# A change to a kernel

A Trainium2 kernel in Tile for eight cores. Each change is traced through the code before it is run; then its result is given, and at the end why.

## The inputs

From the reference program:

~~~python
D_MODEL = 1024
BATCH = 1
SEQ = 1024
DEPTH = 1
DEC_BATCH = 1
DEC_SEQ = 2048
PAST_LEN = 128
MIX_WIDTH = 2 * D_MODEL
W_A = MIX_WIDTH // 2
W_B = MIX_WIDTH - W_A
CHUNK = 128
A_HEADS = 4
A_HEAD_DIM = W_A // A_HEADS
B_GROUP_CH = 16
B_GROUPS = W_B // B_GROUP_CH
B_STATE = 64
N_DIR = 2
PROJ_COLS = 3 * W_A + 2 * W_B
EPS = 1e-6
DT_MIN = 1e-3
DT_MAX = 1e-1
kernel_name = "hymba_gmlp_s5_bidir_encoder"
_drawn_inputs = setup_float32
def setup_float32(seed: int = 0) -> dict:
    key = jax.random.key(0)
    ks = jax.random.split(key, 24)
    f32 = jnp.float32
    x_prompt = jax.random.normal(ks[0], (BATCH, SEQ, D_MODEL), f32)
    x_sample = jax.random.normal(ks[1], (DEC_BATCH, DEC_SEQ, D_MODEL), f32)
    norm_g = 1.0 + 0.05 * jax.random.normal(ks[2], (DEPTH, D_MODEL), f32)
    w_in = jax.random.normal(ks[3], (DEPTH, D_MODEL, PROJ_COLS), f32) * D_MODEL ** -0.5
    ln_g = 1.0 + 0.05 * jax.random.normal(ks[4], (DEPTH, W_A), f32)
    ln_b = 0.02 * jax.random.normal(ks[5], (DEPTH, W_A), f32)
    w_s = jax.random.normal(ks[6], (DEPTH, A_HEADS, CHUNK, CHUNK), f32) * CHUNK ** -0.5
    b_s = 1.0 + 0.1 * jax.random.normal(ks[7], (DEPTH, A_HEADS, CHUNK), f32)
    shp = (DEPTH, N_DIR, B_GROUPS, B_STATE)
    lam_re = -0.5 + 0.01 * jax.random.normal(ks[8], shp, f32)
    lam_im = math.pi * jnp.arange(B_STATE, dtype=f32) + 0.01 * jax.random.normal(ks[9], shp, f32)
    log_dt = jax.random.uniform(ks[10], (DEPTH, N_DIR, B_GROUPS), f32,
                                math.log(DT_MIN), math.log(DT_MAX))
    bshp = (DEPTH, N_DIR, B_GROUPS, B_STATE, B_GROUP_CH)
    b_re = jax.random.normal(ks[11], bshp, f32) * (2 * B_GROUP_CH) ** -0.5
    b_im = jax.random.normal(ks[12], bshp, f32) * (2 * B_GROUP_CH) ** -0.5
    cshp = (DEPTH, N_DIR, B_GROUPS, B_GROUP_CH, B_STATE)
    c_re = jax.random.normal(ks[13], cshp, f32) * (2 * B_STATE) ** -0.5
    c_im = jax.random.normal(ks[14], cshp, f32) * (2 * B_STATE) ** -0.5
    d_skip = jax.random.normal(ks[15], (DEPTH, W_B), f32)
    w_glu = jax.random.normal(ks[16], (DEPTH, W_B, W_B), f32) * W_B ** -0.5
    b_glu = 0.02 * jax.random.normal(ks[17], (DEPTH, W_B), f32)
    w_out = jax.random.normal(ks[18], (DEPTH, MIX_WIDTH, D_MODEL), f32) * MIX_WIDTH ** -0.5
    final_g = 1.0 + 0.05 * jax.random.normal(ks[19], (D_MODEL,), f32)
    return {"x_prompt": x_prompt, "x_sample": x_sample, "norm_g": norm_g, "w_in": w_in,
            "ln_g": ln_g, "ln_b": ln_b, "w_s": w_s, "b_s": b_s,
            "lam_re": lam_re, "lam_im": lam_im, "log_dt": log_dt,
            "b_re": b_re, "b_im": b_im, "c_re": c_re, "c_im": c_im,
            "d_skip": d_skip, "w_glu": w_glu, "b_glu": b_glu, "w_out": w_out,
            "final_g": final_g}
def setup_float32(seed=0):
    import zlib
    import numpy as np
    out = dict(_drawn_inputs(seed))
    spreads = {}
    factors = {'ln_g': 4.592,
     'ln_b': 8.0,
     'lam_re': 64.0,
     'lam_im': 38.792,
     'log_dt': 39.864,
     'b_re': 55.056,
     'b_im': 55.0,
     'c_re': 55.032,
     'c_im': 55.112,
     'b_glu': 64.0,
     'b_s': 3.395,
     'w_glu': 2.717}
    for name, (base, spread) in spreads.items():
        noise = np.random.default_rng([zlib.crc32(name.encode()), seed]).standard_normal(out[name].shape)
        drawn = base * np.exp(spread * noise) if base else spread * noise
        out[name] = __import__('jax').numpy.asarray(drawn.astype(out[name].dtype))
    for name, factor in factors.items():
        out[name] = (out[name] * factor).astype(out[name].dtype)
    return out
def setup_inputs():
    return {k: jnp.asarray(v).astype(jnp.bfloat16) for k, v in setup_float32(0).items()}
~~~

## The kernel

This version passes the check below.

~~~python
import math
from concourse import bass, mybir
from concourse.masks import make_identity
from concourse.kernels.custom_comms.mesh import tile_mesh_einops_device
from concourse.kernels.custom_comms.operand import DstId, remote_transfer
from concourse.libnrt import PhysicalAddress, get_dma_mask_from_physical, logical_to_physical_core_id
BF = mybir.dt.bfloat16
F32 = mybir.dt.float32
ACT = mybir.ActivationFunctionType
ALU = mybir.AluOpType
AX = mybir.AxisListType
GROUPS = [list(range(8))]
ALL = ("core_a", "core_b", "hbm")
EPS = 1e-6
MAGIC = 12582912.0
def input_shard_spec():
    return {
        "x_prompt": (None, ALL, None),
        "x_sample": (None, ALL, None),
        "lam_re": (None, None, ALL, None),
        "lam_im": (None, None, ALL, None),
        "log_dt": (None, None, ALL),
        "b_re": (None, None, ALL, None, None),
        "b_im": (None, None, ALL, None, None),
        "c_re": (None, None, ALL, None, None),
        "c_im": (None, None, ALL, None, None),
        "d_skip": (None, ALL),
    }
def kernel(tc, ins, outs):
    ET = mybir.EngineType
    with tc.manual_schedule(engines={ET.PE, ET.Activation, ET.SP, ET.Pool, ET.DVE}):
        build(tc, ins, outs)
def build(tc, ins, outs):
    nc = tc.nc
    P = 128
    V, G, S = nc.vector, nc.gpsimd, nc.scalar
    from contextlib import ExitStack
    with ExitStack() as es:
        wp = es.enter_context(tc.sbuf_pool(name="w", bufs=1))
        sp = es.enter_context(tc.sbuf_pool(name="s", bufs=1))
        rot = es.enter_context(tc.sbuf_pool(name="rot", bufs=2))
        ps = es.enter_context(tc.psum_pool(name="ps", bufs=1))
        dr = es.enter_context(tc.tile_pool(name="dr", bufs=1, space=bass.MemoryType.DRAM))
        def st(shape, dt=BF, name=None):
            return sp.tile(shape, dt, name=name)
        def s8(name, w=8):
            return st([P, w], F32, name=name)
        def tt(o, a, b, op, e=V):
            e.tensor_tensor(o, a, b, op=op)
        def psum(tag, shape, dt=F32, bufs=1):
            return ps.tile(shape, dt, name=tag, tag=tag, bufs=bufs)
        w_in = ins["w_in"][0, :, :].rearrange("(k p) c -> p k c", p=P)
        def load_w(name, src, c0, tag, pieces=2, e=nc.sync):
            t = wp.tile([P, 8, 1024], BF, name=name, tag=tag)
            n = 1024 // pieces
            for i in range(pieces):
                e.dma_start(out=t[:, :, n * i : n * i + n], in_=src[:, :, c0 + n * i : c0 + n * i + n])
            return t
        x_sb = sp.tile([P, 3, 1024], BF, name="x_sb", tag="XS")
        S.dma_start(out=x_sb[:, 0, :], in_=ins["x_prompt"][0, :, :])
        w_x = wp.tile([P, 8, 1024], BF, name="w_x", tag="wA")
        vec = st([64, P], name="vec")
        vec2 = vec[32:48, :]
        cnat = st([P, 2, P], name="cnat")
        bnat = st([P, 2, 8, 16], name="bnat")
        wsn = sp.tile([P, 4, P], BF, name="wsn", tag="WSN")
        ldt = st([8, 2], name="ldt")
        fg_b = st([P, 1024], name="fg_b")
        nc.sync.dma_start(out=vec[0:8, :], in_=ins["norm_g"][0, :].rearrange("(k p) -> k p", p=P))
        nc.sync.dma_start(out=ldt[:], in_=ins["log_dt"][:, :, :].rearrange("o d (r g) -> (o d r) g", g=2))
        nc.sync.dma_start(out=x_sb[:, 1, :], in_=ins["x_sample"][0, 0:P, :])
        for k in range(2):
            nc.sync.dma_start(
                out=w_x[:, 4 * k : 4 * k + 4, 0:512], in_=w_in[:, 4 * k : 4 * k + 4, 3072:3584]
            )
            if k == 0:
                for i, n in enumerate(["lam_re", "lam_im"]):
                    nc.sync.dma_start(
                        out=vec[8 + 8 * i : 16 + 8 * i, :],
                        in_=ins[n][:, :, :, :].rearrange("o d (r g) p -> (o d r) (g p)", g=2),
                    )
        nc.sync.dma_start(out=x_sb[:, 2, :], in_=ins["x_sample"][0, P : 2 * P, :])
        nc.sync.dma_start(out=w_x[:, :, 512:1024], in_=w_in[:, :, 3584:4096])
        for i, n in enumerate(["b_re", "b_im"]):
            nc.sync.dma_start(
                out=bnat[:, i, :, :],
                in_=ins[n][:, :, :, :, :].rearrange("o d (r g) p c -> (g p) (o d r) c", g=2),
            )
        for i, n in enumerate(["c_re", "c_im"]):
            src = ins[n][:, :, :, :, :].rearrange("o d (r g) c p -> (o d r) c g p", g=2)
            for g in range(2):
                nc.sync.dma_start(out=cnat[:, i, 64 * g : 64 * g + 64], in_=src[:, :, g, :])
        w_z = load_w("w_z", w_in, 2048, "wB")
        w_v = wp.tile([P, 8, 1024], BF, name="w_v", tag="wC")
        ident = st([P, P], name="ident")
        make_identity(nc, ident[:])
        eps = st([P, 1], F32, name="eps")
        G.memset(eps[:], EPS)
        mhalf = st([P, 1], F32, name="mhalf")
        G.memset(mhalf[:], -0.5)
        kk = st([P, 8, 16], F32, name="kk")
        kidx = sp.tile([P, 256], F32, name="kidx", tag="KX")
        io = dict(channel_multiplier=0, allow_small_or_imprecise_dtypes=True)
        G.iota(kk[:, 0:4, 0:8], [[0, 4], [-1, 8]], base=7, **io)
        G.iota(kk[:, 4:8, 0:8], [[0, 4], [1, 8]], base=0, **io)
        G.iota(kk[:, 0:4, 8:16], [[0, 4], [1, 8]], base=1, **io)
        G.iota(kk[:, 4:8, 8:16], [[0, 4], [-1, 8]], base=8, **io)
        G.iota(kidx[:], [[1, 256]], base=0, **io)
        def rstd_of(dst, src, scale, bias, tag):
            t = rot.tile([P, 1], F32, name="rs_" + tag)
            V.tensor_scalar(t[:], src, scale, bias, op0=ALU.mult, op1=ALU.add)
            G.tensor_tensor(dst, t[:], mhalf[:], op=ALU.pow)
        hT = sp.tile([P, 8, 384], BF, name="hT", tag="T3")
        vt = st([P, 64], F32, name="vt")
        ng, lre, lim, ldT = vt[:, 0:8], vt[:, 8:16], vt[:, 16:24], vt[:, 56:64]
        bgl, dsk = vt[:, 32:40], vt[:, 40:41]
        def sq_x(j):
            ss = rot.tile([P, 1], F32, name="ss")
            junk = rot.tile([P, 1024], BF, name="junk", tag="ob", bufs=1)
            S.activation(junk[:], x_sb[:, j, :], ACT.Square, accum_out=ss[:])
            return ss
        def rs_x(ss):
            rs = rot.tile([P, 1], F32, name="rs")
            rstd_of(rs[:], ss[:], 1.0 / 1024, EPS, "x")
            return rs
        def nrm_x(j, rs):
            xn = rot.tile([P, 1024], BF, name="xn", tag="xn")
            V.tensor_scalar(xn[:], x_sb[:, j, :], rs[:], None, op0=ALU.mult)
            return xn
        def tr_x(j, xn):
            tp = psum("tp", [P, 8, P], BF) if j == 2 else psum("y", [P, 8, P], BF, bufs=2)
            for k in range(8):
                nc.tensor.transpose(tp[:, k, :], xn[:, k * P : (k + 1) * P], ident[:])
            return tp
        def ev_x(j, tp):
            n = 4 if j < 2 else 8
            m = 2 if j == 0 else n
            for k in range(0, n, m):
                V.tensor_tensor(
                    hT[:, k : k + m, j * P : (j + 1) * P], tp[:, k : k + m],
                    ng[:, k : k + m].unsqueeze(2).to_broadcast([P, m, P]), op=ALU.mult,
                )
            for k in range(n, 8):
                S.mul(hT[:, k, j * P : (j + 1) * P], tp[:, k], ng[:, k : k + 1])
        xb = sp.tile([P, 3, 1024], BF, name="xb", tag="T1")
        def x_b(i, j, mid=None):
            pt = psum("mm", [P, 512], bufs=3)
            for k in range(8):
                if k == 4 and mid:
                    mid()
                nc.tensor.matmul(
                    pt[:], hT[:, k, j * P : (j + 1) * P], w_x[:, k, 512 * i : 512 * i + 512],
                    start=k == 0, stop=k == 7,
                )
            return lambda: S.copy(xb[:, j, 512 * i : 512 * i + 512], pt[:])
        warm = psum("u", [P, P], F32, bufs=2)
        def warm_up(n):
            for i in range(n):
                nc.tensor.matmul(warm[:], ident[:], ident[:], start=True, stop=True)
        vps = psum("y", [P, 64], BF, bufs=2)
        warm_up(28)
        nc.tensor.transpose(vps[:, 0:8], vec[0:8, :], ident[0:8, 0:8])
        warm_up(16)
        ss0 = rot.tile([P, 2], F32, name="ss0")
        SQ = 640
        junk0 = rot.tile([P, 1024], BF, name="junk0", tag="xn")
        junk1 = rot.tile([P, 1024 - SQ], F32, name="junk1", tag="xn")
        S.activation(junk0[:, :SQ], x_sb[:, 0, :SQ], ACT.Square, accum_out=ss0[:, 0:1])
        V.tensor_tensor_reduce(
            junk1[:], x_sb[:, 0, SQ:], x_sb[:, 0, SQ:], 1.0 / 1024, EPS,
            op0=ALU.mult, op1=ALU.add, accum_out=ss0[:, 1:2],
        )
        ldx = st([8, P], name="ldx")
        V.tensor_copy(
            ldx[:].rearrange("x (g p) -> x g p", g=2), ldt[:].unsqueeze(2).to_broadcast([8, 2, 64])
        )
        V.tensor_copy(vt[:, 0:8], vps[:, 0:8])
        ms0 = rot.tile([P, 1], F32, name="ms0")
        V.scalar_tensor_tensor(ms0[:], ss0[:, 0:1], 1.0 / 1024, ss0[:, 1:2], op0=ALU.mult, op1=ALU.add)
        rs0 = rot.tile([P, 1], F32, name="rs0")
        G.tensor_tensor(rs0[:], ms0[:], mhalf[:], op=ALU.pow)
        ss1 = sq_x(1)
        mask16 = st([P, 16], F32, name="mask16")
        V.tensor_reduce(
            mask16[:], ident[:].rearrange("p (g c) -> p c g", c=16), axis=AX.X, op=ALU.add
        )
        xn0 = nrm_x(0, rs0)
        rs1 = rs_x(ss1)
        tpx = psum("tp", [P, 8, P], BF)
        for k in range(8):
            nc.tensor.transpose(tpx[:, k, :], xn0[:, k * P : (k + 1) * P], ident[:])
        nc.tensor.transpose(vps[:, 56:64], ldx[:], ident[0:8, 0:8])
        nc.tensor.transpose(vps[:, 0:24], vec[0:24, :], ident[0:24, 0:24])
        ev_x(0, tpx)
        V.tensor_copy(vt[:, 8:24], vps[:, 8:24])
        V.tensor_copy(vt[:, 56:64], vps[:, 56:64])
        xn1 = nrm_x(1, rs1)
        warm_up(4)
        dt_ = s8("dt_")
        S.activation(dt_[:], ldT, ACT.Exp)
        ss2_ = sq_x(2)
        tp1 = []
        pt00 = x_b(0, 0, lambda: tp1.append(tr_x(1, xn1)))
        bc = lambda a, n: a.unsqueeze(2).to_broadcast([P, 8, n])
        zr, ya, nf, fr_ = s8("zr"), s8("ya"), s8("nf"), s8("fr_")
        tt(zr[:], lre, dt_[:], ALU.mult)
        V.scalar_tensor_tensor(ya[:], lim, 1.0 / (2 * math.pi), dt_[:], op0=ALU.mult, op1=ALU.mult)
        V.tensor_scalar(nf[:], ya[:], MAGIC, None, op0=ALU.add)
        ev_x(1, tp1[0])
        rs2_ = rs_x(ss2_)
        V.scalar_tensor_tensor(fr_[:], nf[:], MAGIC, ya[:], op0=ALU.subtract, op1=ALU.subtract)
        V.tensor_scalar(fr_[:], fr_[:], -1.0, None, op0=ALU.mult)
        xn2 = nrm_x(2, rs2_)
        angk = st([P, 8, 17], F32, name="angk")
        magk = st([P, 8, 17], F32, name="magk")
        tt(magk[:, :, 0:16], kk[:], bc(zr[:], 16), ALU.mult)
        V.tensor_copy(magk[:, :, 16:17], zr[:].unsqueeze(2))
        rho, th = s8("rho"), s8("th")
        S.activation(th[:], zr[:], ACT.Tanh, scale=0.5)
        S.activation(rho[:], zr[:], ACT.Exp, scale=8.0)
        S.activation(magk[:], magk[:], ACT.Exp)
        dum = st([P, 1], F32, name="dum")
        S.activation(dum[:], mhalf[:], ACT.Silu)
        tt(angk[:, :, 0:16], kk[:], bc(fr_[:], 16), ALU.mult)
        V.tensor_copy(angk[:, :, 16:17], fr_[:].unsqueeze(2))
        pt00()
        n1k = st([P, 8, 17], F32, name="n1k")
        sk = st([P, 8, 17], F32, name="sk")
        ck = st([P, 8, 17], F32, name="ck")
        V.tensor_scalar(n1k[:], angk[:], MAGIC, None, op0=ALU.add)
        V.scalar_tensor_tensor(n1k[:], n1k[:], MAGIC, angk[:], op0=ALU.subtract, op1=ALU.subtract)
        x_b(0, 1)()
        tp2 = tr_x(2, xn2)
        ev_x(2, tp2)
        phi = s8("phi")
        V.tensor_scalar(phi[:], fr_[:], 8.0, None, op0=ALU.mult)
        V.tensor_scalar(nf[:], phi[:], MAGIC, None, op0=ALU.add)
        V.scalar_tensor_tensor(phi[:], nf[:], MAGIC, phi[:], op0=ALU.subtract, op1=ALU.subtract)
        V.tensor_scalar(phi[:, 0:4], phi[:, 0:4], -1.0, None, op0=ALU.mult)
        den, t8 = s8("den"), s8("t8")
        tt(den[:], lre, lre, ALU.mult)
        tt(t8[:], lim, lim, ALU.mult)
        tt(den[:], den[:], t8[:], ALU.add)
        V.reciprocal(den[:], den[:])
        S.activation(sk[:], n1k[:], ACT.Sin, scale=-6.2831845)
        S.activation(ck[:], n1k[:], ACT.Sin, scale=3.1415925)
        magic = st([P, 1], F32, name="magic")
        V.memset(magic[:], MAGIC)
        tabc = sp.tile([P, 8, 256], BF, name="tabc", tag="TC")
        tabs = sp.tile([P, 8, 256], BF, name="tabs", tag="TS")
        angt = sp.tile([P, 6, 256], F32, name="angt", tag="uT")
        angu = sp.tile([P, 2, 256], F32, name="angu", tag="yT0")
        angs = {d: angt[:, n] if n < 6 else angu[:, n - 6] for n, d in enumerate((0, 4, 1, 5, 2, 6, 3, 7))}
        rnd = {}
        def table_ang(d):
            S.mul(angs[d], kidx[:], phi[:, d : d + 1])
            rnd[d] = rot.tile([P, 256], F32, name="rnd", tag=("a1", "a2")[d // 4])
            S.activation(rnd[d][:], kidx[:], ACT.Identity, scale=phi[:, d : d + 1], bias=magic[:])
        def table_arg(d):
            V.scalar_tensor_tensor(angs[d], rnd[d][:], MAGIC, angs[d], op0=ALU.subtract, op1=ALU.subtract)
        def table_sin(d):
            S.activation(tabs[:, d, :], angs[d], ACT.Sin, scale=-6.2831845)
            S.activation(angs[d], angs[d], ACT.Sin, scale=3.1415925)
            S.activation(angs[d], angs[d], ACT.Square)
            if d % 4:
                table_cos(d, G)
        def table_cos(d, e):
            e.tensor_scalar(tabc[:, d, :], angs[d], -2.0, 1.0, op0=ALU.mult, op1=ALU.add)
        x_b(1, 0)()
        table_ang(0)
        cps = psum("y", [P, 2, P], BF, bufs=2)
        for i in range(2):
            nc.tensor.transpose(cps[:, i, :], cnat[:, i, :], ident[:])
        x_b(0, 2)()
        xall_p = dr.tile([1024, P], BF, name="xall_p")
        xall_s = dr.tile([2048, P], BF, name="xall_s")
        tile_mesh_einops_device(
            tc, xall_p[:], xb[:, 0, :], rearrange="R p (S c) -> S (R p) c", sizes={"S": 8},
            replica_groups=GROUPS, stream="xp",
        )
        table_ang(4)
        table_ang(1)
        xk = sp.tile([P, 3, 1024], BF, name="xk", tag="T2")
        tt(ck[:], ck[:], ck[:], ALU.mult)
        h2 = s8("h2")
        V.tensor_scalar(h2[:], ck[:, :, 16], 2.0, None, op0=ALU.mult)
        V.tensor_scalar(ck[:], ck[:], -2.0, 1.0, op0=ALU.mult, op1=ALU.add)
        pr = st([P, 8, 17], F32, name="pr")
        pi = st([P, 8, 17], F32, name="pi")
        tt(pr[:], magk[:], ck[:], ALU.mult)
        tt(pi[:], magk[:], sk[:], ALU.mult)
        npi = st([P, 8, 8], F32, name="npi")
        V.tensor_scalar(npi[:], pi[:, :, 8:16], -1.0, None, op0=ALU.mult)
        cT = st([P, 2, 8, 16], F32, name="cT")
        crn = st([P, 2, 8, 16], name="crn")
        V.tensor_copy(cT[:, 0].rearrange("p x c -> p (x c)"), cps[:, 0])
        V.tensor_scalar(cT[:, 1].rearrange("p x c -> p (x c)"), cps[:, 1], -1.0, None, op0=ALU.mult)
        V.tensor_copy(crn[:], cT[:])
        nr, ni, fr, fi = s8("nr"), pi[:, :, 16], s8("fr"), s8("fi")
        V.scalar_tensor_tensor(nr[:], magk[:, :, 16], 1.0, th[:], op0=ALU.add, op1=ALU.mult)
        tt(nr[:], nr[:], ck[:, :, 16], ALU.mult)
        tt(nr[:], nr[:], h2[:], ALU.subtract)
        tt(fr[:], nr[:], lre, ALU.mult)
        tt(t8[:], ni, lim, ALU.mult)
        tt(fr[:], fr[:], t8[:], ALU.add)
        tt(fr[:], fr[:], den[:], ALU.mult)
        tt(fi[:], ni, lre, ALU.mult)
        tt(t8[:], nr[:], lim, ALU.mult)
        tt(fi[:], fi[:], t8[:], ALU.subtract)
        tt(fi[:], fi[:], den[:], ALU.mult)
        bb = st([P, 2, 8, 16], F32, name="bb")
        tb = st([P, 8, 16], F32, name="tb")
        tt(bb[:, 0], bnat[:, 0], bc(fr[:], 16), ALU.mult)
        tt(tb[:], bnat[:, 1], bc(fi[:], 16), ALU.mult)
        tt(bb[:, 0], bb[:, 0], tb[:], ALU.subtract)
        tt(bb[:, 1], bnat[:, 1], bc(fr[:], 16), ALU.mult)
        tt(tb[:], bnat[:, 0], bc(fi[:], 16), ALU.mult)
        tt(bb[:, 1], bb[:, 1], tb[:], ALU.add)
        def outer(dst, a, b_, e, pair, halves, parts=(0, 1)):
            for h in halves:
                r = slice(4 * h, 4 * h + 4)
                ar_, ai_ = (t[:, r].unsqueeze(3).to_broadcast([P, 4, 8, 16]) for t in a)
                br_, bi_ = (b_[:, i, r].unsqueeze(2).to_broadcast([P, 4, 8, 16]) for i in range(2))
                for i in parts:
                    ta, tb2 = pair()
                    e.tensor_tensor(ta, ar_, (br_, bi_)[i], op=ALU.mult)
                    e.tensor_tensor(tb2, ai_, (bi_, br_)[i], op=ALU.mult)
                    e.tensor_tensor(dst[:, i, r], ta, tb2, op=(ALU.subtract, ALU.add)[i])
        win = sp.tile([P, 2, 8, 8, 16], BF, name="win", tag="W4")
        og = sp.tile([P, 2, 4, 8, 16], F32, name="og", tag="zbT")
        pair_v = lambda: [rot.tile([P, 4, 8, 16], F32, name="ov", tag="xr")[:] for _ in range(2)]
        pair_g = lambda: [og[:, 0], og[:, 1]]
        table_ang(5)
        table_arg(0)
        table_arg(4)
        wout = st([P, 2, 8, 8, 16], name="wout")
        outer(wout, (pr[:, :, 8:16], npi[:]), cT, G, pair_g, (0,))
        outer(win, (pr[:, :, 0:8], pi[:, :, 0:8]), bb, V, pair_v, (0, 1))
        bblk = st([P, 2, 8, 2, 16], name="bblk")
        x_b(1, 1)()
        table_ang(2)
        table_sin(0)
        x_b(1, 2)()
        table_ang(6)
        table_sin(4)
        for d in (1, 5):
            table_arg(d)
        def b_blk():
            G.memset(bblk[:], 0.0)
            for g in range(2):
                r = slice(64 * g, 64 * g + 64)
                G.tensor_copy(bblk[r, :, :, g, :], bb[r])
        tile_mesh_einops_device(
            tc, xall_s[:].rearrange("(r j p) c -> r j p c", r=8, j=2), xb[:, 1:3, :],
            rearrange="R p j (S c) -> S R j p c", sizes={"S": 8}, replica_groups=GROUPS, stream="xs",
        )
        nc.sync.dma_start(out=xk[:, 0, :], in_=xall_p[:].rearrange("(k s) c -> k (s c)", s=8))
        nc.sync.dma_start(out=w_v[:, :, 0:512], in_=w_in[:, :, 1024:1536])
        nc.sync.dma_start(out=xk[:, 1:3, :], in_=xall_s[:].rearrange("(t k s) c -> k t (s c)", t=2, s=8))
        w_zb = load_w("w_zb", w_in, 4096, "wA")
        nc.sync.dma_start(out=w_v[:, :, 512:1024], in_=w_in[:, :, 1536:2048])
        nc.sync.dma_start(out=vec2[8:9, :], in_=ins["d_skip"][:, :])
        nc.sync.dma_start(out=vec2[0:8, :], in_=ins["b_glu"][0, :].rearrange("(k p) -> k p", p=P))
        nc.sync.dma_start(out=wsn[:], in_=ins["w_s"][0, :, :, :].rearrange("h p q -> p h q"))
        lng_b = sp.tile([P, 1024], BF, name="lng_b", tag="W4")
        nc.sync.dma_start(out=lng_b[:], in_=ins["ln_g"][:, :].to_broadcast([P, 1024]))
        lnb2 = st([P, 1024], name="lnb2")
        rank2 = st([P, 4, P], name="rank2")
        G.memset(lnb2[:], 0.0)
        G.memset(lnb2[0:2, :], 1.0)
        G.memset(rank2[:], 0.0)
        nc.sync.dma_start(out=lnb2[0:1, :], in_=ins["ln_b"][:, :])
        nc.sync.dma_start(out=rank2[1:2], in_=ins["b_s"][:, :, :])
        nc.sync.dma_start(out=fg_b[:], in_=ins["final_g"][:].unsqueeze(0).to_broadcast([P, 1024]))
        PIECES = tuple((32 * m, 32, 256 * m) for m in range(4))
        for a, n, o in PIECES:
            w = 8 * n
            for g in range(P // n):
                nc.sync.dma_start(
                    out=x_sb[n * g : n * g + n, 2, o : o + w],
                    in_=ins["x_sample"][0, P + a : P + a + n, w * g : w * g + w],
                )
        fgh, pairs = {}, {}
        def load_pieces():
            t = sp.tile([P, 256], BF, name="fgh", tag="WSN")
            q = sp.tile([P, P], F32, name="pairs", tag="KX")
            fgh[32], pairs[32] = t, q[:]
            for g in range(4):
                nc.sync.dma_start(
                    out=t[32 * g : 32 * g + 32, :],
                    in_=ins["final_g"][256 * g : 256 * g + 256].unsqueeze(0).to_broadcast([32, 256]),
                )
            tt(q[:, 0:64], ident[:, 0:64], ident[:, 64:128], ALU.add, G)
            tt(q[:, 0:32], q[:, 0:32], q[:, 32:64], ALU.add, G)
            for g in range(1, 4):
                G.tensor_copy(q[:, 32 * g : 32 * g + 32], q[:, 0:32])
        ones = st([P, 1], name="ones")
        G.memset(ones[:], 1.0)
        def late_vec():
            vps2 = psum("y", [P, 32], BF, bufs=2)
            nc.tensor.transpose(vps2[:, 0:9], vec2[0:9, :], ident[32:41, 32:41])
            V.tensor_scalar(vt[:, 32:40], vps2[:, 0:8], 0.5, None, op0=ALU.mult)
            V.tensor_copy(vt[:, 40:41], vps2[:, 8:9])
        outer(wout, (pr[:, :, 8:16], npi[:]), cT, G, pair_g, (1,))
        hbt = sp.tile([P, 7296], BF, name="hbt", tag="HB")
        hb = hbt[:, 0:6272].rearrange("p (i d c) -> p i d c", i=2, d=8)
        G.memset(hb[:, :, 0:4, 1:2], 0.0)
        G.memset(hb[:, :, 0:4, 133:134], 0.0)
        G.memset(hb[:, :, 4:8, 130:131], 0.0)
        G.memset(hb[:, :, 4:8, 390:391], 0.0)
        winT = sp.tile([P, 2, 8, P], BF, name="winT", tag="winT")
        def win_T(i):
            wt = psum("y", [P, 8, P], BF, bufs=2)
            for d in range(8):
                nc.tensor.transpose(wt[:, d, :], win[:, i, d].rearrange("p s c -> p (s c)"), ident[:])
            S.copy(winT[:, i], wt[:])
        kdr = dr.tile([P, 240], BF, name="kdr")
        toep = hbt[:, 6272:7296].rearrange("p (g f) -> p g f", g=8)
        def lags():
            kps = psum("mm", [P, 240], bufs=3)
            for r in range(4):
                o = kps[32 * r : 32 * r + 32, :]
                lf = [bblk[:, i, r].rearrange("p g c -> p (g c)") for i in range(2)]
                lb = [bblk[:, i, 4 + r].rearrange("p g c -> p (g c)") for i in range(2)]
                first = True
                for i in range(2):
                    mm = [
                        (o[:, 0:112], lb[i], wout[:, i, 4 + r, 1:8, :].rearrange("p t c -> p (t c)")),
                        (o[:, 112:128], lb[i], crn[:, i, 4 + r, :]),
                        (o[:, 112:128], lf[i], crn[:, i, r, :]),
                        (o[:, 128:240], lf[i], wout[:, i, r, 0:7, :].rearrange("p t c -> p (t c)")),
                    ]
                    for n, (oo, l, rr) in enumerate(mm):
                        nc.tensor.matmul(
                            oo, l, rr, start=first, stop=i == 1 and n == 3,
                            skip_group_check=True, tile_position=(0, 32 * r),
                        )
                        first = False
            kall = st([P, 240], name="kall")
            V.tensor_copy(kall[:], kps[:])
            V.scalar_tensor_tensor(
                kall[:, 112:128], mask16[:], dsk, kps[:, 112:128], op0=ALU.mult, op1=ALU.add
            )
            nc.sync.dma_start(out=kdr[:], in_=kall[:])
            for s in range(8):
                nc.sync.dma_start(
                    out=toep[16 * s : 16 * s + 16, :, :],
                    in_=kdr[:, 16 * (7 - s) : 16 * (7 - s) + 128].rearrange("(g c) f -> c g f", c=16),
                )
        X8 = sp.tile([P, 8, 384], BF, name="X8", tag="X8")
        xgs = {}
        def x_g(t):
            xg = xgs[t] = rot.tile([P, 8, 8, 16], BF, name="xg", tag="xn")
            S.copy(xg[:], xk[:, t, :].rearrange("k (s g c) -> k g s c", s=8, c=16))
        def x_8(t):
            tp = psum("y", [P, 8, P], BF, bufs=2)
            xg = xgs[t]
            for g in range(8):
                nc.tensor.transpose(tp[:, g, :], xg[:, g].rearrange("k s c -> k (s c)"), ident[:])
            V.tensor_copy(X8[:, :, t * P : (t + 1) * P], tp[:])
        def scan(seq, r, before_h=None):
            k0, n, c0 = ((0, 128, 2), (128, 256, 134))[seq]
            ub = rot.tile([P, 2, 2, n], BF, name="ub", tag="ub", bufs=3)
            for d in range(2):
                dp = d * 4 + r
                up = psum("u", [P, 2, 256], bufs=2)
                for g in range(2):
                    for i in range(2):
                        nc.tensor.matmul(
                            up[64 * g : 64 * g + 64, i, 0:n],
                            winT[:, i, dp, 64 * g : 64 * g + 64],
                            X8[:, 2 * r + g, k0 : k0 + n],
                            start=i == 0, stop=i == 1, skip_group_check=True, tile_position=(0, 64 * g),
                        )
                S.copy(ub[:, :, d, :], up[:, :, 0:n])
            tc_, ts_ = (t[:].rearrange("p (d r) k -> p d r k", d=2)[:, :, r, 0:n] for t in (tabc, tabs))
            a1 = rot.tile([P, 2, n], BF, name="a1", tag="a1")
            a2 = rot.tile([P, 2, n], BF, name="a2", tag="a2")
            if seq == 0 and r == 0:
                table_cos(0, V)
                table_cos(4, V)
            gg = rot.tile([P, 2, 2, n], BF, name="up_", tag="up_")
            tt(a1[:], ub[:, 0], tc_, ALU.mult)
            tt(a2[:], ub[:, 1], ts_, ALU.mult)
            tt(gg[:, 0], a1[:], a2[:], ALU.add)
            tt(a1[:], ub[:, 1], tc_, ALU.mult)
            tt(a2[:], ub[:, 0], ts_, ALU.mult)
            tt(gg[:, 1], a1[:], a2[:], ALU.subtract)
            for i in range(2):
                for d in range(2):
                    dp = d * 4 + r
                    o = gg[:, i, d, :]
                    if d:
                        o = rev(o)
                    V.tensor_tensor_scan(
                        o, rho[:, dp : dp + 1].to_broadcast([P, n]), o, 0.0, op0=ALU.mult, op1=ALU.add
                    )
            if before_h:
                before_h()
            for i, op in ((0, ALU.subtract), (1, ALU.add)):
                b1 = rot.tile([P, 2, n], BF, name="b1", tag="b1")
                b2 = rot.tile([P, 2, n], BF, name="b2", tag="b2")
                tt(b1[:], gg[:, i], tc_, ALU.mult)
                tt(b2[:], gg[:, 1 - i], ts_, ALU.mult)
                hv = hb[:, i].rearrange("p (d r) k -> p d r k", d=2)[:, :, r, :]
                tt(hv[:, :, c0 : c0 + n], b1[:], b2[:], op, G)
        yks, yTs = {}, {}
        def y_out(t):
            yp = [psum("u" if t == 2 else "y", [P, 4, P], bufs=2) for _ in range(2)]
            for g in range(8):
                nc.tensor.matmul(
                    yp[g % 2][:, g // 2, :], X8[:, g, t * P : (t + 1) * P], toep[:, g, :],
                    start=g < 2, stop=False, skip_group_check=True,
                )
            c0 = 2 if t == 0 else 134 + (t - 1) * P
            for r in range(4):
                for d in range(2):
                    cc = c0 - 1 if d == 0 else c0 + 1
                    for i in range(2):
                        for g in range(2):
                            rows = slice(64 * g, 64 * g + 64)
                            nc.tensor.matmul(
                                yp[g][:, r, :], hb[rows, i, d * 4 + r, cc : cc + P],
                                wout[rows, i, d * 4 + r].rearrange("p t c -> p (t c)"),
                                start=False, stop=r == 3 and d == 1 and i == 1, skip_group_check=True,
                                tile_position=(64 * g, 0),
                            )
            yk = yks[t] = rot.tile([P, 8, P], BF, name="yk", tag="yk")
            yv = yk[:].rearrange("k t (r g c) -> k r g t c", g=2, c=16)
            for g in range(2):
                S.activation(
                    yv[:, :, g], yp[g][:].rearrange("k r (t c) -> k r t c", c=16), ACT.Gelu_apprx_tanh
                )
        def y_T(t):
            if t == 0:
                yTs[0] = sp.tile([P, 1, 1024], BF, name="yT0", tag="yT0")
            if t == 1:
                yTs[1] = sp.tile([P, 2, 1024], BF, name="yT1", tag="TC")
            yT = yTs[min(t, 1)]
            tp = psum("y", [P, 8, P], BF, bufs=2) if t == 2 else psum("tp", [P, 8, P], BF)
            for s in range(8):
                nc.tensor.transpose(tp[:, s, :], yks[t][:, s, :], ident[:])
            S.mul(yT[:, max(t - 1, 0), :].rearrange("c (k s) -> c k s", s=8), tp[:].rearrange("c s k -> c k s"), 0.5)
        gyall = sp.tile([P, 3072], BF, name="gyall", tag="T2")
        gyp = gyall[:, 0:1024].rearrange("p (s f) -> p s f", s=8)
        gys = gyall[:, 1024:3072].rearrange("p (s f) -> p s f", s=8)
        def send_y(seq):
            src = yTs[seq][:].rearrange("c t f -> c (t f)")
            tile_mesh_einops_device(
                tc, (gyp, gys)[seq][:], src.rearrange("c (s f) -> c s f", s=8),
                rearrange="R P S F -> S P R F", replica_groups=GROUPS, stream=f"y{seq}",
            )
        uT = sp.tile([P, 8, 384], BF, name="uT", tag="uT")
        zT = st([P, 8, 384], name="zT")
        zbT = st([P, 8, 384], name="zbT")
        def proj_T(w, c, func, dst):
            pt = psum("mm", [P, 384], bufs=3)
            for k in range(8):
                nc.tensor.matmul(pt[:], w[:, k, c * P : (c + 1) * P], hT[:, k, :], start=k == 0, stop=k == 7)
            S.activation(dst[:, c, :], pt[:], func)
        vn = sp.tile([P, 3, 1024], BF, name="vn", tag="T1")
        gvs = {}
        def proj_v(j, i):
            if i == 0:
                gvs[j] = (
                    rot.tile([P, 1024], F32, name="gv", tag="xr"), rot.tile([P, 2, 6], F32, name="bst")
                )
            gv, bst = gvs[j]
            pt = psum("mm", [P, 512], bufs=3)
            for k in range(8):
                nc.tensor.matmul(
                    pt[:], hT[:, k, j * P : (j + 1) * P], w_v[:, k, 512 * i : 512 * i + 512],
                    start=k == 0, stop=k == 7,
                )
            S.activation(gv[:, 512 * i : 512 * i + 512], pt[:], ACT.Gelu_apprx_tanh)
            V.bn_stats(bst[:, i, :], gv[:, 512 * i : 512 * i + 512])
            if i == 1:
                mv = rot.tile([P, 2], F32, name="mv")
                V.bn_aggr(mv[:], bst[:].rearrange("p a b -> p (a b)"))
                rv = rot.tile([P, 1], F32, name="rv")
                rstd_of(rv[:], mv[:, 1:2], 1.0, EPS, "v")
                nm = rot.tile([P, 1], F32, name="nm")
                V.tensor_scalar(nm[:], mv[:, 0:1], rv[:], -1.0, op0=ALU.mult, op1=ALU.mult)
                lns[j] = gv, rv, nm
        lns = {}
        def ln_v(j):
            gv, rv, nm = lns[j]
            S.activation(gv[:], gv[:], ACT.Identity, scale=rv[:], bias=nm[:])
            G.tensor_tensor(vn[:, j, :], gv[:], lng_b[:], op=ALU.mult)
        wsT = st([P, 4, P], name="wsT")
        def spatial():
            tp = psum("tp", [P, 4, P], BF)
            for h in range(4):
                nc.tensor.transpose(tp[:, h, :], wsn[:, h, :], ident[:])
            S.copy(wsT[:], tp[:])
        def row_sums():
            rsp = psum("mm", [1, 512], bufs=3)
            nc.tensor.matmul(rsp[:], ones[:], wsT[:].rearrange("p h q -> p (h q)"), start=True, stop=True)
            S.copy(rank2[0:1], rsp[:].rearrange("o (h q) -> o h q", h=4))
        svb = []
        def bias_table():
            t = sp.tile([P, 8, P], F32, name="svb", tag="winT")
            for h in range(2):
                pt = psum("mm", [P, 4, P], bufs=3)
                for n in range(4):
                    c = 4 * h + n
                    nc.tensor.matmul(
                        pt[:, n], lnb2[:, c * P : (c + 1) * P], rank2[:, c // 2],
                        start=n == 0, stop=n == 3, skip_group_check=True,
                    )
                S.copy(t[:, 4 * h : 4 * h + 4], pt[:])
            svb.append(t)
        def gmlp(c, j0, j1):
            n = j1 - j0
            sv = psum("mm", [P, n, P], bufs=3) if n == 1 else psum("u", [P, n, P], bufs=2)
            for j in range(n):
                nc.tensor.matmul(
                    sv[:, j], vn[:, j0 + j, c * P : (c + 1) * P], wsT[:, c // 2, :],
                    start=j == 0, stop=j == n - 1, skip_group_check=True,
                )
            cols = uT[:, c, j0 * P : j1 * P].rearrange("p (j q) -> p j q", j=n)
            t = rot.tile([P, n, P], F32, name="svt", tag="svt")
            tt(t[:], sv[:], svb[0][:, c].unsqueeze(1).to_broadcast([P, n, P]), ALU.add)
            tt(cols, t[:], cols, ALU.mult, V if n == 1 or c % 3 else G)
        ybT = sp.tile([P, 8, 384], BF, name="ybT", tag="T3")
        def glu(t):
            gy = gyp if t == 0 else gys[:, :, (t - 1) * P : t * P]
            sg = rot.tile([P, 8, P], F32, name="sg0", tag="xr")
            def gate(c0):
                r = slice(c0, c0 + 4)
                yb = ybT[:, r, t * P : (t + 1) * P]
                V.scalar_tensor_tensor(yb, sg[:, r], 1.0, gy[:, r, :], op0=ALU.add, op1=ALU.mult)
                tt(yb, yb, zbT[:, r, t * P : (t + 1) * P], ALU.mult)
            for c in range(8):
                pt = psum("mm", [P, P], bufs=3)
                for k in range(8):
                    nc.tensor.matmul(
                        pt[:], wl["g"][:, k, c * P : (c + 1) * P], gy[:, k, :], start=k == 0, stop=k == 7
                    )
                S.activation(sg[:, c], pt[:], ACT.Tanh, bias=bgl[:, c : c + 1])
                if c == 3:
                    gate(0)
            return lambda: gate(4)
        def write_rows(dst, ob, fin):
            nc.sync.dma_start(out=dst[:, 0], in_=ob[:])
            for a, b in ((1, 4), (4, 8)):
                nc.sync.dma_start(out=dst[:, a:b], in_=fin[:, a - 1 : b - 1])
        def run(gen):
            while True:
                try:
                    next(gen)
                except StopIteration as e:
                    return e.value
        def out_first(hooks):
            fin = wp.tile([P, 7, 1024], BF, name="fin", tag="wD")
            rows = out_rows(0, hooks)
            next(rows)
            with tc.collective(
                replica_groups=GROUPS, shared_outs=[fin[:]], sems=2, stream="o0"
            ) as tcc:
                ob = run(rows)
                send_to_root(tc, tcc, fin[:], ob[:], tcc.sems)
            for arm in tc.SwitchCoreId([mybir.EngineType.SP]):
                if arm.logical % 8 == 0:
                    write_rows(outs[0][0, :, :].rearrange("(r p) d -> p r d", p=P), ob, fin)
        def out_rows(j, hooks={}):
            xr = rot.tile([P, 1024], F32, name="xr", tag="xr")
            xf = sp.tile([P, 1024], F32, name="xf", tag="TS")
            ssh = rot.tile([P, 3], F32, name="ssh")
            cuts = (0, 512, 896, 1024)
            for i in range(3):
                h = slice(cuts[i], cuts[i + 1])
                n = cuts[i + 1] - cuts[i]
                pt = psum("mm", [P, n], bufs=3)
                for m in range(16):
                    k = (m + 8) % 16 if j == 0 else m
                    src = uT if k < 8 else ybT
                    nc.tensor.matmul(
                        pt[:], src[:, k % 8, j * P : (j + 1) * P], w_o[k // 8][:, k % 8, h],
                        start=m == 0, stop=m == 15,
                    )
                    for f in hooks.get((i, m), ()):
                        f()
                tt(xr[:, h], pt[:], x_sb[:, j, h], ALU.add)
                junk = rot.tile([P, n], BF, name="junk2", tag="ob", bufs=1)
                S.activation(junk[:], xr[:, h], ACT.Square, accum_out=ssh[:, i : i + 1])
                tt(xf[:, h], xr[:, h], fg_b[:, h], ALU.mult, G)
                if i == 0:
                    yield
            s01 = rot.tile([P, 1], F32, name="s01")
            tt(s01[:], ssh[:, 0:1], ssh[:, 1:2], ALU.add)
            V.tensor_scalar(s01[:], s01[:], 1.0 / 1024, EPS, op0=ALU.mult, op1=ALU.add)
            rs = rot.tile([P, 1], F32, name="rs2")
            rstd_of(rs[:], ssh[:, 2:3], 1.0 / 1024, s01[:], "o")
            ob = rot.tile([P, 1024], BF, name="ob", tag="xn")
            V.tensor_scalar(ob[:, 0:512], xf[:, 0:512], rs[:], None, op0=ALU.mult)
            V.tensor_scalar(ob[:, 512:1024], xf[:, 512:1024], rs[:], None, op0=ALU.mult)
            return ob
        def out_second():
            fin = sp.tile([P, 7, 1024], BF, name="fin1", tag="HB")
            with tc.collective(
                replica_groups=GROUPS, shared_outs=[fin[:]], sems=2, stream="o1"
            ) as tcc:
                ob = run(out_rows(1))
                send_to_root(tc, tcc, fin[:], ob[:], tcc.sems)
            for arm in tc.SwitchCoreId([mybir.EngineType.SP]):
                if arm.logical % 8 == 0:
                    dst = outs[1][0, :, :].rearrange("(r j p) d -> p j r d", j=2, p=P)[:, 0]
                    write_rows(dst, ob, fin)
        def out_third():
            fin2 = wp.tile([P, 7, 1024], BF, name="fin2", tag="wB")
            obh = sp.tile([P, 1024], BF, name="obh", tag="X8")
            with tc.collective(
                replica_groups=GROUPS, shared_outs=[fin2[:]], sems=8, stream="o2"
            ) as tcc:
                def send(m):
                    a, n, o = PIECES[m]
                    send_to_root(
                        tc, tcc, fin2[a : a + n], obh[:, o : o + 8 * n], tcc.sems[2 * m : 2 * m + 2], P // n
                    )
                out_pieces(obh, send)
            rows = outs[1][0, :, :].rearrange("(r j p) c -> p j r c", j=2, p=P)[:, 1]
            for arm in tc.SwitchCoreId([mybir.EngineType.SP]):
                if arm.logical % 8 == 0:
                    for a, n, o in PIECES:
                        dst = rows[a : a + n]
                        nc.sync.dma_start(
                            out=dst[:, 0].rearrange("t (g c) -> g t c", c=8 * n), in_=obh[:, o : o + 8 * n]
                        )
                        for r0, r1 in ((1, 4), (4, 8)):
                            nc.sync.dma_start(out=dst[:, r0:r1], in_=fin2[a : a + n, r0 - 1 : r1 - 1])
        def out_pieces(obh, send):
            xf2 = sp.tile([P, 1024], F32, name="xf2", tag="TS")
            def rs_of(m, ssh):
                last = len(PIECES) - 1
                pss = psum("y", [P, 1], bufs=2)
                rs = rot.tile([P, 1], F32, name="rs2")
                for i in range(1 + (m == last)):
                    nc.tensor.matmul(
                        pss[:], pairs[PIECES[m][1]], ssh[:, i : i + 1], start=i == 0, stop=i == (m == last)
                    )
                S.activation(rs[:], pss[:], ACT.Sqrt, scale=1.0 / 1024, bias=eps[:])
                V.reciprocal(rs[:], rs[:])
                return rs
            def finish(m, rs):
                a, n, o = PIECES[m]
                end = o + 8 * n
                mid = end if end < 1024 else o + 4 * n
                V.tensor_scalar(obh[:, o:mid], xf2[:, o:mid], rs[:], None, op0=ALU.mult)
                if mid < end:
                    S.mul(obh[:, mid:end], xf2[:, mid:end], rs[:])
                send(m)
            prev = None
            for m, (a, n, o) in enumerate(PIECES):
                t0, width = 2 * P + a, 8 * n
                ssh = rot.tile([P, 2], F32, name="ssh2")
                cuts = (0, width) if m < len(PIECES) - 1 else (0, width - 128, width)
                for i in range(len(cuts) - 1):
                    c0, w = cuts[i], cuts[i + 1] - cuts[i]
                    cols = slice(o + c0, o + c0 + w)
                    pt = psum("mm", [P, w], bufs=3)
                    last = m == len(PIECES) - 1
                    if last:
                        nc.tensor.matmul(
                            pt[:], ident[:], x_sb[:, 2, cols], start=True, stop=False, skip_group_check=True
                        )
                    for k in range(16):
                        if 0 < m < len(PIECES) - 1 and k == 11:
                            rs = rs_of(*prev)
                        src = uT if k < 8 else ybT
                        for g in range(P // n):
                            nc.tensor.matmul(
                                pt[n * g : n * g + n, :], src[:, k % 8, t0 : t0 + n],
                                w_o[k // 8][:, k % 8, width * g + c0 : width * g + c0 + w],
                                start=not last and k == 0, stop=k == 15,
                                skip_group_check=True, tile_position=(0, n * g),
                            )
                    if last and i == 0:
                        rs = rs_of(*prev)
                    if 0 < m < len(PIECES) - 1:
                        finish(m - 1, rs)
                    y = pt
                    if m < len(PIECES) - 1:
                        y = rot.tile([P, w], F32, name="xr", tag="xr")
                        tt(y[:], pt[:], x_sb[:, 2, cols], ALU.add)
                    junk = rot.tile([P, w], BF, name="junk2", tag="ob", bufs=1)
                    S.activation(junk[:], y[:], ACT.Square, accum_out=ssh[:, i : i + 1])
                    if prev and i == 0 and m == len(PIECES) - 1:
                        finish(m - 1, rs)
                    tt(xf2[:, cols], y[:], fgh[n][:, c0 : c0 + w], ALU.mult)
                prev = m, ssh
            finish(len(PIECES) - 1, rs_of(*prev))
        dense = [lambda c=c: proj_T(w_z, c, ACT.Silu, zT) for c in range(8)]
        dense += [lambda c=c: proj_T(w_zb, c, ACT.Silu, zbT) for c in range(8)]
        dense += [lambda j=j, i=i: proj_v(j, i) for j in range(3) for i in range(2)]
        u_ = [lambda c=c: proj_T(wl["u"], c, ACT.Gelu_apprx_tanh, uT) for c in range(8)]
        dense += u_
        wo_src = ins["w_out"][0, :, :].rearrange("(k p) c -> p k c", p=P)
        w_o, wl = [], {}
        def load_u():
            wl["u"] = load_w("w_u", w_in, 0, "wD")
        def load_g():
            wl["g"] = load_w("w_g", ins["w_glu"][0, :, :].rearrange("(k p) c -> p k c", p=P), 0, "wB", 1)
        at = {
            2: [lambda: x_g(0)],
            4: [lambda: win_T(0), b_blk],
            5: [lambda: win_T(1), lambda: x_8(0), lambda: table_sin(1)],
            6: [lambda: scan(0, 0), lambda: table_sin(5)],
            7: [lambda: (table_arg(2), table_arg(6), table_ang(3)), lambda: x_g(1)],
            8: [lambda: scan(0, 1), lambda: table_sin(2), lambda: (table_ang(7), table_arg(3), table_arg(7))],
            9: [lambda: table_sin(6), lambda: x_g(2), load_u],
            10: [lambda: x_8(1), late_vec],
            11: [lambda: scan(0, 2), lambda: table_sin(3)],
            12: [lags, lambda: x_8(2), lambda: table_sin(7)],
            13: [lambda: scan(0, 3), load_g],
            14: [spatial],
            15: [lambda: scan(1, 0), row_sums],
            16: [lambda: w_o.append(load_w("w_o0", wo_src[:, 0:8, :], 0, "wA", 1))],
            19: [lambda: scan(1, 1, lambda: ln_v(0))],
            20: [lambda: y_out(0)],
            22: [
                lambda: y_T(0),
                lambda: send_y(0),
                lambda: scan(1, 2),
            ],
            23: [lambda: ln_v(1)],
            24: [lambda: ln_v(2)],
            25: [lambda: scan(1, 3)],
            28: [bias_table],
            27: [lambda: w_o.append(load_w("w_o1", wo_src[:, 8:16, :], 0, "wC", 1, S)), load_pieces],
        }
        for n, f in enumerate(dense):
            for g in at.get(n, ()):
                g()
            f()
        for c in range(8):
            tt(uT[:, c, :], uT[:, c, :], zT[:, c, :], ALU.mult)
        gate0 = glu(0)
        for c in range(2):
            gmlp(c, 0, 1)
        y_out(1)
        for c in range(2, 5):
            gmlp(c, 0, 1)
        gate0()
        y_out(2)
        hooks = {(0, m): [lambda c=c: gmlp(c, 0, 1)] for m, c in ((2, 5), (3, 6), (5, 7))}
        hooks[0, 1] = [lambda: y_T(1)]
        hooks[0, 4] = [lambda: y_T(2), lambda: send_y(1)]
        for c in range(8):
            hooks[(0, 9 + 2 * c) if c < 4 else (1, 4 * c - 14)] = [lambda c=c: gmlp(c, 1, 3)]
        out_first(hooks)
        glu(1)()
        out_second()
        glu(2)()
        S.activation(dum[:], eps[:], ACT.Sqrt)
        out_third()
def rev(a):
    n = a.shape[-1]
    (ps_, pn), (s, _) = a.ap
    return bass.AP(a.tensor, a.offset + (n - 1) * s, [[ps_, pn], [-s, n]])
def send_to_root(tc, tcc, fin, ob, sems, groups=1):
    for arm in tc.SwitchCoreId([mybir.EngineType.Pool]):
        rank = arm.logical % 8
        phys = [
            logical_to_physical_core_id(arm.logical - rank + r, arm.node_id_4, trn_type="TRN2")
            for r in range(8)
        ]
        masks = [get_dma_mask_from_physical(p, phys[0]) for p in phys]
        pa = PhysicalAddress.from_phys(phys[0], node_id=arm.node_id_4)
        if rank:
            n = ob.shape[0] // groups
            def part(mask, g):
                bits = [b for b in range(mask.bit_length()) if mask >> b & 1]
                return sum(1 << b for b in bits[g::groups])
            w = ob.shape[1]
            tcc.remote_dma_fused(
                [
                    remote_transfer(
                        dst_ids=[DstId(rid=pa.rid, pnc=pa.pnc)],
                        dma_engine_mask=part(masks[rank], g),
                        remote_sem=sems[rank // 4].sem,
                        src=ob[g * n : g * n + n],
                        dst=fin[:, rank - 1, g * w : g * w + w],
                    )
                    for g in range(groups)
                ]
            )
        else:
            tcc.wait_entry_barrier(synchronizes=[fin])
            for h, (a, b) in enumerate(((1, 4), (4, 8))):
                tcc.wait_inc(
                    sems[h], sum(m.bit_count() for m in masks[a:b]), acquire=[fin[:, a - 1 : b - 1]]
                )
~~~

## The check

Each version is built for the chip and then run in the instruction-level simulator with its race detector on. The run must end, and the outputs must be finite and agree with the reference within bounds. A version can fail by a data race, a semaphore race, a deadlock, NaN or inf, wrong values, a read of memory that it has not written, or a refusal by the build. The simulator fills memory that was never written with NaN and refuses most reads of bytes that still belong to an earlier tile. Tile gives a tile its slot at its first write; tiles of one tag take their slots in the order in which the code first writes them, while other ready work may be reordered; a deadlock over slots is found when the kernel is built.

## Change 1, to the kernel above

~~~diff
--- before.py
+++ after.py
@@ -203,10 +203,10 @@
         pt00 = x_b(0, 0, lambda: tp1.append(tr_x(1, xn1)))
         bc = lambda a, n: a.unsqueeze(2).to_broadcast([P, 8, n])
         zr, ya, nf, fr_ = s8("zr"), s8("ya"), s8("nf"), s8("fr_")
+        ev_x(1, tp1[0])
         tt(zr[:], lre, dt_[:], ALU.mult)
         V.scalar_tensor_tensor(ya[:], lim, 1.0 / (2 * math.pi), dt_[:], op0=ALU.mult, op1=ALU.mult)
         V.tensor_scalar(nf[:], ya[:], MAGIC, None, op0=ALU.add)
-        ev_x(1, tp1[0])
         rs2_ = rs_x(ss2_)
         V.scalar_tensor_tensor(fr_[:], nf[:], MAGIC, ya[:], op0=ALU.subtract, op1=ALU.subtract)
         V.tensor_scalar(fr_[:], fr_[:], -1.0, None, op0=ALU.mult)
@@ -809,9 +809,9 @@
             7: [lambda: (table_arg(2), table_arg(6), table_ang(3)), lambda: x_g(1)],
             8: [lambda: scan(0, 1), lambda: table_sin(2), lambda: (table_ang(7), table_arg(3), table_arg(7))],
             9: [lambda: table_sin(6), lambda: x_g(2), load_u],
-            10: [lambda: x_8(1), late_vec],
+            10: [lambda: x_8(1)],
             11: [lambda: scan(0, 2), lambda: table_sin(3)],
-            12: [lags, lambda: x_8(2), lambda: table_sin(7)],
+            12: [late_vec, lags, lambda: x_8(2), lambda: table_sin(7)],
             13: [lambda: scan(0, 3), load_g],
             14: [spatial],
             15: [lambda: scan(1, 0), row_sums],
~~~

### Trace

1. The diff, hunk by hunk.
 - Hunk 1 moves `ev_x(1, tp1[0])` from after the `nf` instruction to before `tt(zr[:], lre, dt_[:], ALU.mult)`. It touches `hT[:, :, 128:256]`, the PSUM tile from `tr_x(1, xn1)` (tag "y"), `ng`, and the Vector and Scalar queues.
 - Hunk 2 drops `late_vec` from `at[10]`.
 - Hunk 2 puts `late_vec` first in `at[12]`, ahead of `lags`, `x_8(2)` and `table_sin(7)`. It touches a `vps2` tile of tag "y" (bufs=2), `vec2`, `vt[:, 32:41]`, the PE and Vector queues.

2. Hunk 1, existence of operands. `tp1` is filled by `mid()` inside `x_b(0, 0, ...)` at k == 4, which has run when `pt00 = ...` returns. So `tp1[0]` exists at the new place. `ng = vt[:, 0:8]` was written by `V.tensor_copy(vt[:, 0:8], vps[:, 0:8])` long before. `hT` columns 128:256 are next read by `x_b(0, 1)`, still later.

3. Hunk 1, order per queue. For j = 1, n = 4 and m = 4: one Vector multiply on k 0..3, then four `S.mul` on k 4..7. The Vector multiply now stands before three small operations on `zr`, `ya`, `nf`. None of these shares bytes with hT or the PSUM tile. On Scalar, the instructions between the old and new place are none: `tt`, `scalar_tensor_tensor` and `tensor_scalar` are all Vector. So the Scalar order is unchanged.

4. Could hunk 1 close a cycle? The Vector multiply waits on PE transposes of `xn1`; `xn1` comes from `nrm_x(1, rs1)`, earlier on Vector. The PE's x_b(0, 0) needs `hT[:, :, 0:128]`, written by `ev_x(0, tpx)` earlier on Vector and Scalar, and `w_x`. Nothing in that chain needs `zr`, `ya` or `nf`. `dt_` is issued on Scalar before `ss2_`, ahead of the multiplies. No cycle. Tag "y" is also unaffected: the transposes keep their place.

5. Hunk 2, the reads of what `late_vec` writes. It writes `vt[:, 32:40]` (`bgl`) and `vt[:, 40:41]` (`dsk`). Does something read these between dense 10 and dense 12? At 11: `scan(0, 2)` and `table_sin(3)` use `winT`, `X8`, `tabc`, `tabs`, `rho`, `hb`, `kidx`-derived angles; neither touches `vt`. `dsk` is read in `lags` through `V.scalar_tensor_tensor(kall[:, 112:128], mask16[:], dsk, ...)`. List order at 12 is `late_vec` then `lags`, so the writer is earlier on the same Vector queue, and Tile tracks that read after write. `bgl` is first read in `glu(0)`, after the dense loop.

6. Sources of `late_vec`. `vec2[0:9]` is `vec[32:41]`, loaded by sync DMAs before the dense loop; nothing rewrites it. The transpose operands start at partition 32 on both sides, as before. `ident` is permanent.

7. The tag "y" rotation. Before: at 10, `x_8(1)` then `vps2`; at 12, `x_8(2)` takes the next. After: at 10 `x_8(1)`, at 12 `vps2`, then `lags`, then `x_8(2)`. `scan` uses "u", `lags` uses "mm", and the projections "mm". So the sequence of "y" first writes is x_8(1), vps2, x_8(2), identical. `vps2` reuses the slot before x_8(1)'s, namely x_8(0)'s, whose reader is `V.tensor_copy(X8[...])` at 5, long issued. Does x_8(2) then stall on anything later? It takes x_8(1)'s slot, read by Vector at 10.

8. Is there a deadlock around `lags`? On PE: vps2's transpose, kps matmuls, X8 transposes. On Vector: two vt writes, kall copy, scalar_tensor_tensor, X8 copy. Each Vector instruction waits on an earlier PE instruction; PE waits only on Vector work of earlier steps and on `kps`'s "mm" slot, freed by Scalar activations of proj_T. The "mm" sequence is also unchanged.

9. PSUM: `vps2` is its own bank in tag "y"; PE writes and Vector reads are ordered by the tile dependency. The Trainium skill warns of a collision on one bank and quadrant; the two "y" tiles are in separate banks, and kps is in another tag. The DVE stale read warning for a just-written [P,1] scalar: `vt[:, 40:41]` is now written closer to its use, but `V.tensor_copy(kall[:], kps[:])` lies between, and Tile supplies the wait for same-engine reads.

10. DMA timing: a later `late_vec` gives the vec2 loads more time; its wait on them stays. Values are computed identically, and no shape or buffer grows.

11. Weighing: both hunks are order changes on unchanged operands. The riskiest access is `dsk` in `lags`, closed by `late_vec` standing first in `12: [late_vec, lags, ...]`. The forecast is a pass.

Verdict before the run: it passes the check (chance of passing: 96 in 100).

### Result

The version passed the check.

## Why change 1 passed

A near version read memory that it had not written, or went out of bounds:

~~~text
concourse.bass_interp.WorkerFailure: Worker process crashed during simulation: 1 (exit code 1), 2 (exit code 1), 3 (exit code 1), 4 (exit code 1), 5 (exit code 1), 6 (exit code 1), 7 (exit code 1)
Worker 1 raised RuntimeError: Attempt to read data for sbuf tensor vt_155 (id: 22) accessed memory that's uninitialized
(The other workers' errors are in this exception's `raised`, and on stderr.)
~~~

From that version to this one:

~~~diff
--- before.py
+++ after.py
@@ -812,6 +812,6 @@
             10: [lambda: x_8(1)],
             11: [lambda: scan(0, 2), lambda: table_sin(3)],
-            12: [lags, lambda: x_8(2), lambda: table_sin(7)],
-            13: [lambda: scan(0, 3), late_vec, load_g],
+            12: [late_vec, lags, lambda: x_8(2), lambda: table_sin(7)],
+            13: [lambda: scan(0, 3), load_g],
             14: [spatial],
             15: [lambda: scan(1, 0), row_sums],
~~~

The riskiest spot is `dsk`, which is `vt[:, 40:41]`. `lags` reads it as the per-partition scalar of `V.scalar_tensor_tensor(kall[:, 112:128], mask16[:], dsk, ...)`, and its only writer is `V.tensor_copy(vt[:, 40:41], vps2[:, 8:9])` in `late_vec`. The rule comes from the code and the message: the write must be issued before the read, since a dependency can only be traced to a write already issued.

Here `12: [late_vec, lags, ...]` keeps that order. Moving the call from slot 10 strands no other reader: slot 11 holds `scan(0, 2)` and `table_sin(3)`, which do not read `vt`, nor do the `proj_T` calls of dense 10 and 11, and `bgl` waits for `glu(0)`.

The near version had `lags` at 12 and `late_vec` at 13. Its run stopped with a read of `vt_155` that is "uninitialized". The message names the tensor but no columns; `dsk` is the read, since the differing lines move only `late_vec`, and of the two slices that it writes `lags` reads `dsk` while `bgl` is first read in `glu(0)`.

The other hunk moves `ev_x(1, tp1[0])`, one Vector and four Scalar multiplies, ahead of three independent Vector instructions: it needs `tp1` and `ng`, both written by instructions already issued, and shares no bytes with `zr`, `ya` or `nf`. Whether the moved order holds on a chip was not run.

The trace in hindsight. Step 5 decided it: `dsk` is read in `lags`, and `late_vec` stands ahead of it in the list. The near version's message confirms that this order is what matters.

Step 8 is false in "PE waits only on Vector work of earlier steps and on `kps`'s "mm" slot". The `lags` matmuls also read `bblk` and `wout`, written on Pool; `x_8(2)` reads `xg`, copied on Scalar; and `vps2`'s transpose waits for the `vec2` DMAs. All of these are issued earlier, so the absence of a cycle stands.

The pass settles the open doubt about a deadlock around `lags`. Step 9's word that Tile supplies the same-engine wait is not seen in printed lines.

To carry over. When a call that fills part of a shared tile is moved later in a staged schedule, find the first reader of each slice it fills and check that the call still comes before it, including the order inside one slot's list.
